# A change to a kernel

A Trainium2 kernel in raw Bass. Each change is traced through the code before it is run; then its result is given, and at the end why.

## The inputs

From the reference program:

~~~python
D_MODEL = 1024
BATCH = 1
SEQ = 256
DEPTH = 2
EPS = 1e-6
ROPE_THETA = 10000.0
D_FF = 2816
CONV_K = 4
BLOCK = 128
D_MIX = 2 * D_MODEL
SSD_WIDTH = D_MIX // 2
SSD_HEAD_DIM = 64
SSD_HEADS = SSD_WIDTH // SSD_HEAD_DIM
SSD_GROUPS = 2
SSD_STATE = 128
SSD_CONV_DIM = SSD_WIDTH + 2 * SSD_GROUPS * SSD_STATE
SSD_CHUNK = 128
ML_WIDTH = D_MIX - SSD_WIDTH
ML_HEADS = 4
ML_V_DIM = ML_WIDTH // ML_HEADS
ML_QK_DIM = ML_V_DIM // 2
ML_CHUNK = 128
HY_SPLITS = (SSD_WIDTH, SSD_CONV_DIM, SSD_HEADS, ML_HEADS * ML_QK_DIM, ML_HEADS * ML_QK_DIM,
             ML_WIDTH, ML_WIDTH, ML_HEADS, ML_HEADS)
HY_IN = sum(HY_SPLITS)
ATT_HEAD_DIM = 64
ATT_HEADS = D_MODEL // ATT_HEAD_DIM
IDX_HEADS = ATT_HEADS // 2
IDX_DIM = ATT_HEAD_DIM
TOPK_MAX = 256
SA_SPLITS = (ATT_HEADS * ATT_HEAD_DIM, ATT_HEAD_DIM, ATT_HEAD_DIM, IDX_HEADS * IDX_DIM, IDX_DIM, IDX_HEADS)
SA_IN = sum(SA_SPLITS)
N_EVEN = (DEPTH + 1) // 2
N_ODD = DEPTH // 2
GRID_W = 64
NA_HEADS = 8
NA_HEAD_DIM = 64
def setup_inputs(seed=0):
    out = dict(first_inputs(seed))
    for name, value in second_inputs(seed + 1).items():
        if name != "x":
            out[name + "_2"] = value
    return out
def setup_inputs(seed=0):
    import zlib
    import numpy as np
    out = dict(_drawn_inputs(seed))
    spreads = {}
    factors = {'hy_conv_b': 2.89,
     'hy_d_skip': 3.611,
     'hy_igate_bias': 64.0,
     'hy_mlstm_norm': 3.438,
     'sa_q_norm': 8.0,
     'sa_k_norm': 8.0,
     'na_q_norm_2': 8.0,
     'na_k_norm_2': 8.0,
     'na_rpb_2': 5.971,
     'gla_gf_up_2': 2.669,
     'gla_gf_bias_2': 22.546,
     'gla_gb_bias_2': 43.04,
     'gla_out_norm_2': 3.886,
     'mla_cq_norm_2': 8.0,
     'mla_ckv_norm_2': 8.0,
     'mla_q_norm_2': 8.0,
     'mla_k_norm_2': 8.0,
     'ffn2_norm_2': 2.696,
     'gla_gb_up_2': 8.0}
    for name, (base, spread) in spreads.items():
        noise = np.random.default_rng([zlib.crc32(name.encode()), seed]).standard_normal(out[name].shape)
        drawn = base * np.exp(spread * noise) if base else spread * noise
        out[name] = __import__('jax').numpy.asarray(drawn.astype(out[name].dtype))
    for name, factor in factors.items():
        out[name] = (out[name] * factor).astype(out[name].dtype)
    return out
~~~

## The kernel

This version passes the check below. Parts that the changes do not touch are left out, as marked.

~~~python
from contextlib import ExitStack
import concourse.bass as bass
import numpy as np
from concourse import mybir
F32 = mybir.dt.float32
F32R = mybir.dt.float32r
BF16 = mybir.dt.bfloat16
I32 = mybir.dt.int32
ALU = mybir.AluOpType
ACT = mybir.ActivationFunctionType
AX = mybir.AxisListType
P = 128
# ... lines 13 to 19 left out
NEG = -1e30
# ... lines 21 to 52 left out
SA_ROW = P + S
# ... lines 54 to 134 left out
def two_blocks(nc, A, out):
    with ExitStack() as ctx:
# ... lines 137 to 178 left out
        bank = ctx.enter_context(nc.psum_tensor("bank", [P, 4, 512], F32))
# ... lines 180 to 219 left out
        with ExitStack() as m:
# ... lines 221 to 224 left out
            with ExitStack() as g:
# ... lines 226 to 231 left out
                sa_sc = sb("sa_sc", [P, SA_ROW], where=g)
                sa_m8 = sb("sa_m8", [P, TT, 8], where=g)
                sa_bias = sb("sa_bias", [P, SA_ROW], F32R, where=g)
# ... lines 235 to 239 left out
                sa_m = sb("sa_m", [P, 2, 2, TT], where=g)
# ... lines 241 to 693 left out
        def mean_root_vector(t, n, d, behind_sum=None, wanted=False):
# ... lines 695 to 698 left out
            t.link(dve.tensor_reduce(stat[:, 0, 0:n], squares[:, 0:n * d].rearrange("p (n d) -> p n d", n=n), AX.X,
# ... lines 700 to 1486 left out
        def sparse_tensor(t):
# ... lines 1488 to 1498 left out
            pe.matmul(acc[:, 2, 0:SA_ROW], sa_ident[:, :], sa_bias[:, :], start=True, stop=False, skip_group_check=True)
# ... lines 1500 to 1515 left out
            score_banks, flip_bank, value_bank = head_banks(t, 1)
            for i in range(SA_H + 3):
                if i < SA_H:
# ... lines 1519 to 1524 left out
                    b = score_banks[i % 2]
                    pe.matmul(bank[:, b, 0:SA_ROW], sa_ident[:, :], sa_bias[:, :], start=True, stop=False,
# ... lines 1527 to 1590 left out
        def sparse_scalar(t):
# ... lines 1592 to 1645 left out
            score_banks, flip_bank, value_bank = head_banks(t, 1)
            for i in range(SA_H + 3):
                if i < SA_H:
                    act.wait_ge(sa_max, i + 1)
                    for a, o, n in SA_PARTS:
                        ins = act.activation(sa_prob[:, i % 3, o:o + n], bank[:, score_banks[i % 2], o:o + n], ACT.Exp,
                                             bias=sa_m[:, i % 2, 0, a:a + 1], scale=head_root(i)[:, a:a + 1],
                                             accum_out=sa_m[:, i % 2, 1, a:a + 1])
# ... lines 1654 to 1671 left out
        def sparse_vector(t):
# ... lines 1673 to 1686 left out
                t.link(ins)
            def joined(v, heads):
                tmp = temps(heads)
                dve.tensor_tensor(v[:, :, :, 0:32], tmp[0], tmp[1], ALU.subtract)
                t.link(dve.tensor_tensor(v[:, :, :, 32:64], tmp[2], tmp[3], ALU.add))
            plain = (cos, sin, sin, cos)
            gained = [sa_rope[:, n, :, :] for n in range(4)]
            root_col_vector(t)
            dve.wait_ge(later_in, later_loaded(0))
            t.see(root_row_ready)
            dve.tensor_scalar(sa_ident[:, :], ident, NEG, None, ALU.mult)
            for a, o, n in SA_PARTS:
                dve.tensor_scalar(sa_bias[:, o:o + n], late(C_CAUS + a * S, n), 0.0, None, ALU.is_lt)
            g_lo, g_hi = (rows[:, R_SAQ + n:R_SAQ + n + 32].unsqueeze(1).to_broadcast([P, TT, 32]) for n in (0, 32))
            for n, (table, g) in enumerate(((cos, g_lo), (sin, g_hi), (sin, g_lo), (cos, g_hi))):
                ins = dve.tensor_tensor(sa_rope[:, n, :, :], table, g, ALU.mult)
            t.link(ins)
            project_vector(t, 2)
            t.banks.take(by_piece=True)
            all_taken(t)
            turn(head_views(sa, SA_QI, SA_IH + 1), SA_IH + 1, plain)
            joined(head_views(sa, SA_QI, SA_IH + 1), SA_IH + 1)
            for n in range(2):
                ins = dve.tensor_copy(sa_kd[:, :, 1, n * 64:(n + 1) * 64], sa[:, :, SA_KI:SA_KI + 64])
            t.link(ins)
            dve.sem_inc(flip_src, 2)
            dve.wait_ge(squares_ready, t.see(squares_ready))
            t.link(dve.tensor_reduce(stat[:, 0, 16:18], squares[:, 1024:1024 + TT * 64].rearrange("p (a d) -> p a d", a=TT),
                                     AX.X, ALU.add))
            y = root_vector(t, stat[:, 0, 16:18], 64)
            v = head_views(sa, SA_K, 1)
            k_rows = sa[:, :, SA_K:SA_K + 64]
            t.link(dve.tensor_tensor(k_rows, k_rows, y.unsqueeze(2).to_broadcast([P, TT, 64]), ALU.mult))
            t.link(dve.tensor_tensor(v, v, rows[:, R_SAK:R_SAK + 64].unsqueeze(1).unsqueeze(1)
                                     .to_broadcast([P, TT, 1, 64]), ALU.mult))
            turn(v, 1, plain)
            joined(v, 1)
            for n in range(2):
                ins = dve.tensor_copy(sa_kd[:, :, 0, n * 64:(n + 1) * 64], k_rows)
            t.link(ins)
            dve.sem_inc(flip_src, 1)
            first, second = head_views(sa, 0, 8), head_views(sa, 512, 8)
            b = t.banks.take(by_piece=True)
            dve.wait_ge(taken[b], t.banks.uses[b])
            turn(first, 8, gained, some=slice(0, 4))
            next_lo(t)
            next_lo(t)
            for _ in range(3):
                t.banks.take()
            b = t.banks.take(by_piece=True)
            dve.wait_ge(taken[b], t.banks.uses[b])
            turn(first, 8, gained, some=slice(4, 8))
            dve.wait_ge(squares_ready, t.see(squares_ready))
            joined(first, 8)
            dve.sem_inc(flip_src, 2)
            t.link(dve.tensor_reduce(stat[:, 0, 0:16], squares[:, 0:1024].rearrange("p (n d) -> p n d", n=16), AX.X, ALU.add))
            dve.sem_inc(norm_src, 1)
            root_vector(t, stat[:, 0, 0:16], 64)
            for _ in range(4 + 4):
                t.banks.take()
            t.banks.take(by_piece=True)
            for _ in range(2):
                t.banks.take()
            t.banks.take(by_piece=True)
            t.banks.take()
            score_banks, flip_bank, value_bank = head_banks(t)
            dve.wait_ge(sa_summed, 1)
            for turn_n in range(TOPK // 8):
                rest = acc[:, 2, :] if turn_n == 0 else sa_sc
                for a, o, n in SA_PARTS:
                    ins = dve.max(sa_m8[:, a, :], rest[:, o:o + n])
                t.link(ins)
                for a, o, n in SA_PARTS:
                    ins = dve.match_replace(sa_sc[:, o:o + n], sa_m8[:, a, :], rest[:, o:o + n], TAKEN_KEY)
                t.link(ins)
            for a, o, n in SA_PARTS:
                ins = dve.scalar_tensor_tensor(sa_bias[:, o:o + n], sa_sc[:, o:o + n], 0.5 * TAKEN_KEY,
                                               sa_bias[:, o:o + n].bitcast(F32), ALU.is_gt, ALU.max)
            ins.then_inc(sa_mask, 1)
            for i in range(SA_H + 3):
# ... lines 1767 to 1774 stand in the diff
                if 0 <= h < SA_H:
                    dve.wait_ge(sa_exp, h + 1)
                    t.link(dve.reciprocal(sa_r[:, h % 2, :], sa_m[:, h % 2, 1, :]))
                    for a, o, n in SA_PARTS:
                        ins = dve.tensor_scalar(sa_prob[:, h % 3, o:o + n], sa_prob[:, h % 3, o:o + n],
                                                sa_r[:, h % 2, a:a + 1], None, ALU.mult)
                    ins.then_inc(sa_norm, 1)
                if i == 2:
                    dve.wait_ge(squares_ready, t.see(squares_ready))
                    t.link(dve.tensor_reduce(stat[:, 0, 16:32], squares[:, 0:1024].rearrange("p (n d) -> p n d", n=16), AX.X,
                                             ALU.add))
                if i == 3:
                    root_vector(t, stat[:, 0, 16:32], 64)
                if i in (4, 5):
                    turn(second, 8, gained, ((0, 1), (2, 3))[i - 4])
                if i == 6:
                    joined(second, 8)
                    dve.sem_inc(flip_src, 1)
                for n, step in enumerate(LOW_STEPS):
                    if step == i:
                        split_lo(t, n0 + 7 + n)
                h = i - 3
                if h >= 0:
                    dve.wait_ge(sa_out_hi, h + 1)
                    r = 64 * (h % 2)
                    dve.tensor_tensor(hT[r:r + 64, 1, h // 2, :], bank[r:r + 64, value_bank, 0:S],
                                      hT[r:r + 64, 0, h // 2, :].bitcast(F32), ALU.subtract).then_inc(sa_out_lo, 1)
            t.piece = n0 + 9
        def triple_sync(t, l):
            def load_z(tiles):
                for i in tiles:
                    load_cols(t, A["w_in_2"][l], i * COLS, min(COLS, Z_IN - i * COLS))
            def load_gates(n):
                for i in range(4):
                    load_cols(t, A["w_in_2"][l], Z_GT + n * D + i * COLS)
            load_z(Z_TILES[0:6])
            load_rows(t, A["mla_w_uq_2"][l], 0, MLA_H * MLA_QK)
            load_rows(t, A["mla_w_ukv_2"][l], 0)
            load_z(Z_TILES[6:])
            load_gates(0)
            for r in (0, 2):
                load_rows(t, A["w_br_na_2"][l], r)
            load_gates(1)
            for r in (0, 2):
                load_rows(t, A["w_br_gla_2"][l], r)
            load_gates(2)
            for r in (0, 2):
                load_rows(t, A["w_br_mla_2"][l], r)
            for r in range(0, 8, 2):
                load_rows(t, A["w_out_2"][l], r)
        def later_loaded(l):
            return 16 * (SA_LATER + LAYER_LATER * (l + 1))
        def evicted(t, b):
            return taken[b], t.banks.uses[b]
        def flip_banks(t, src, n, rows_out=P, order=None):
            pe, made = t.e, []
            for k0 in range(0, n, 2):
                b = claim(t)
                for k in range(k0, min(k0 + 2, n)):
                    for a in range(TT):
                        o = (k - k0) * S + a * P
                        mm = pe.transpose(bank[0:rows_out, b, o:o + P], src(k, a), ident if order is None else order)
                mm.then_inc(full[b], 1)
                made.append(evicted(t, b))
            return made
        def gate_scalar(t, n):
            act = t.e
            b = t.banks.take(by_piece=True)
            next_hi(t)
            if n in (4, 8):
                act.wait_ge(gt_free, t.see(gt_free))
            act.wait_ge(piece_done, through(t))
            c = n % 4 * COLS
            for a in range(TT):
                ins = act.activation(gt[:, a, c:c + COLS], halves(b)[:, a, :], ACT.Tanh, scale=root_half[:, a:a + 1])
            ins.then_inc(taken[b], 1)
        def branch_tensor(t, k0):
            pe = t.e
            if k0 == 0:
                acc_is_free(t)
# ... lines 1855 to 2022 left out
        def na_vector(t, l):
# ... lines 2024 to 2034 left out
            for i in range(NA_H + 4):
                if i < NA_H:
# ... lines 2037 to 2043 left out
                    dve.tensor_reduce(soft_m[:, i % 2, 0, :], s, AX.X, ALU.max, negate=True).then_inc(na_max, 1)
# ... lines 2045 to 2274 left out
        def mla_vector(t, l):
# ... lines 2276 to 2287 left out
            for i in range(MLA_H + 3):
                if i < MLA_H:
# ... lines 2290 to 2296 left out
                    t.link(dve.tensor_reduce(soft_m[:, i % 2, 0, :], halves(b), AX.X, ALU.max, negate=True))
# ... lines 2298 to 2507 left out
        def triple_vector(t, l):
# ... lines 2509 to 2549 left out
            dve.tensor_reduce(stat[:, 0, 0:8], squares[:, 0:1536].rearrange("p (n d) -> p n d", n=8), AX.X, ALU.add)
            t.link(dve.tensor_reduce(stat[:, 0, 8:16], k_squares.rearrange("p (n d) -> p n d", n=8), AX.X, ALU.add))
# ... lines 2552 to 2883 left out
~~~

## The check

Each version is built for the chip and then run in the instruction-level simulator with its race detector on. The run must end, and the outputs must be finite and agree with the reference within bounds. A version can fail by a data race, a semaphore race, a deadlock, NaN or inf, wrong values, a read of memory that it has not written, or a refusal by the build. The simulator fills memory that was never written with NaN and refuses most reads of bytes that still belong to an earlier tile.

## Change 1, to the kernel above

~~~diff
--- before.py
+++ after.py
@@ -1767,8 +1767,8 @@
                 if i < SA_H:
                     dve.wait_ge(sa_score, i + 1)
                     for a, o, n in SA_PARTS:
-                        ins = dve.tensor_reduce(sa_m[:, i % 2, 0, a:a + 1], bank[:, score_banks[i % 2], o:o + n], AX.X,
-                                                ALU.max, negate=True)
+                        ins = dve.tensor_tensor_reduce(sa_sc[:, o:o + n], bank[:, score_banks[i % 2], o:o + n], sa_bias[:, o:o + n].bitcast(F32), -1.0, 1e30,
+                                                ALU.add, ALU.min, sa_m[:, i % 2, 0, a:a + 1])
                     t.link(ins)
                     dve.tensor_tensor(sa_m[:, i % 2, 0, :], sa_m[:, i % 2, 0, :], head_root(i), ALU.mult).then_inc(sa_max, 1)
                 h = i - 1
~~~

### Trace

1. There is one hunk, in the head loop of `sparse_vector`. It replaces `dve.tensor_reduce(sa_m[:, i % 2, 0, a:a + 1], bank[...], AX.X, ALU.max, negate=True)` by `dve.tensor_tensor_reduce`. The destination column in `sa_m` and the PSUM operand `bank[:, score_banks[i % 2], o:o + n]` stay. New are a full-width write to `sa_sc[:, o:o + n]`, a read of `sa_bias[:, o:o + n].bitcast(F32)`, and the constants -1.0 and 1e30 with `ALU.add`, `ALU.min`. No wait, increment, allocation or loop bound changes.

2. Meaning of the arithmetic. Read positionally, the call is out, in0, in1, scale, initial value, op0, op1, accumulator. It then forms `-(bank + bias)` and folds with min from 1e30. The Trainium skill does not say how scale and initial value enter this instruction, so that reading rests on the argument order.

3. Does adding the bias shift the maximum? `sa_bias` is first written by `... 0.0, None, ALU.is_lt`, giving 0 or 1, and later by `ALU.is_gt, ALU.max`, again 0 or 1. An allowed key adds 0, which is exact. A dropped key already holds about -1e30, because PE adds `sa_ident` (`ident` times `NEG`) times `sa_bias` into the bank; adding 1 vanishes in fp32. Negated, dropped keys are about 1e30 and allowed keys are -score. The min is therefore -max over allowed keys, the number the old line produced. If the scale were applied to the bank before the add, allowed keys would still give -score and dropped keys about 1e30.

4. Could the initial 1e30 win? Only if no allowed key exists in a row. A causal row contains its own position and the top-k step keeps some keys, so an ordinary score is always smaller. No inf arises: 1e30 is well inside fp32.

5. Shapes. `SA_ROW = P + S` is 128 + 256 = 384. `sa_sc` and `sa_bias` are both `[P, SA_ROW]`, and the same `o:o + n` slices are already used on both in the `scalar_tensor_tensor` that makes the mask. The accumulator slot is `[P, 1]`. The rows of `SA_PARTS` are left out, but every operand uses the same slice.

6. Operand rules. One input is PSUM and one SBUF, and the Trainium skill's PSUM page allows at most one PSUM tensor input to a VectorE instruction. The output is SBUF fp32. All operands start at partition 0, so the hazard of two SBUF inputs in different quadrants does not apply.

7. Who else needs `sa_sc`? Its printed uses are `dve.max`, `dve.match_replace` and the mask-making `scalar_tensor_tensor`, all on DVE and all before the loop. That last reader ends with `ins.then_inc(sa_mask, 1)`. PE's masked matmul reads `sa_bias` and feeds `sa_score`; the left-out PE lines hold its wait on `sa_mask`. DVE then runs `dve.wait_ge(sa_score, i + 1)`. For i = 0 this puts the new write behind the last read of the keys. No later printed line reads `sa_sc`, so scratch contents are harmless.

8. Is the read of `sa_bias` ordered? It was written by that same DVE instruction, before `sa_mask`, and is not written again in the loop. PE reads it concurrently for the next head, and these two SBUF reads do not conflict.

9. Trips. i = 0: wait `sa_score` 1, the parts write disjoint `sa_sc` columns and two `sa_m` columns, then `t.link(ins)` precedes the multiply by `head_root(i)`. i = 2: `sa_m[:, 0, 0, :]` is overwritten; trip 1 had h = 0 and waited `sa_exp` 1, so ACT has used head 0's bias. The rewrite of `sa_sc` follows trip 1's link. Last head, `SA_H - 1`: the same pattern; later trips skip the branch.

10. Bank side: the same bank is read between `sa_score` and `sa_max`, as the increment still sits on the multiply after the link. ACT's exp waits `sa_max` at `i + 1`, so no PSUM overlap is added.

11. Weighing: no race, wait or value fault is found. The riskiest new access is the scratch write to `sa_sc`, closed by `dve.wait_ge(sa_score, i + 1)` behind `sa_mask`. What remains is whether the builder accepts this instruction with min and whether scale acts as read in step 2. The forecast is that the version passes, with a build refusal as the main alternative.

Verdict before the run: it passes the check (chance of passing: 75 in 100).

### Result

The version passed the check.

## Why change 1 passed

A near version produced NaN or inf:

~~~text
NonfiniteError: dt.float32@bank_set+1024:[[2048, 128], [1, 128]]_acted has 4880 nonfinite elements, 29.78515625%
~~~

From that version to this one:

~~~diff
--- before.py
+++ after.py
@@ -1768,6 +1768,6 @@
                     dve.wait_ge(sa_score, i + 1)
                     for a, o, n in SA_PARTS:
-                        ins = dve.tensor_tensor_reduce(sa_sc[:, o:o + n], bank[:, score_banks[i % 2], o:o + n], sa_bias[:, o:o + n].bitcast(F32), 1.0, -1e30,
-                                                ALU.add, ALU.max, sa_m[:, i % 2, 0, a:a + 1])
+                        ins = dve.tensor_tensor_reduce(sa_sc[:, o:o + n], bank[:, score_banks[i % 2], o:o + n], sa_bias[:, o:o + n].bitcast(F32), -1.0, 1e30,
+                                                ALU.add, ALU.min, sa_m[:, i % 2, 0, a:a + 1])
                     t.link(ins)
                     dve.tensor_tensor(sa_m[:, i % 2, 0, :], sa_m[:, i % 2, 0, :], head_root(i), ALU.mult).then_inc(sa_max, 1)
~~~

The change could most easily break at the sign of the row statistic. The code decides this: the removed `tensor_reduce` stored a negated maximum (`negate=True`), and `act.activation(..., ACT.Exp, bias=sa_m[:, i % 2, 0, a:a + 1], ...)` adds that value, after the multiply by `head_root(i)`, to the scaled score. The new constants keep the sign: `-1.0`, `1e30`, `ALU.min` give min(-(score + bias)), which is -max over kept keys. `sa_bias` holds 0 on kept keys, and a dropped key becomes about 1e30 and loses the min.

The near version differs only in `1.0, -1e30` and `ALU.max`. It stores +max, so Exp receives scaled score plus scaled maximum and can overflow fp32. Its message counts 4880 nonfinite elements, and 4880 of 128 x 128 = 16384 is 29.785%. The `_acted` suffix suggests an activation result. That this is the Exp above, over a 128-column part, is likely; the message does not name the line, and `SA_PARTS` is left out.

The scratch write to `sa_sc` is safe because its last printed reader carries `ins.then_inc(sa_mask, 1)`, PE's left-out wait on `sa_mask` comes before the matmuls that feed `sa_score`, and the first trip that writes it starts at `dve.wait_ge(sa_score, i + 1)`; from trip to trip the rewrite follows the previous trip's `t.link(ins)`. The simulator pass does not settle the chip; not run there.

The trace in hindsight. Steps 2 and 3 decided it: they read the call as a negated sum folded by min and found -max, the value the old line stored. The trace did not say what a positive statistic would do in Exp, which is the fault the near version shows. The pass settles the doubt left in the weighing: the builder takes this instruction with min, and the outputs agree with the reference, which fits the argument order assumed in step 2. Step 2 was a reading by position. Step 5 leaned on the left-out `SA_PARTS`, and step 7 on a left-out PE wait on `sa_mask`.

To carry over. When a negated max reduction that feeds an Exp bias is replaced by a fused reduce, check that scale, initial value and fold operation together still give minus the maximum, and that the new full-width output lands in scratch whose last reader is already ordered.
